# A change to a kernel

A Trainium2 kernel in raw Bass. Each change is traced through the code before it is run; then its result is given, and at the end why.

## The inputs

From the reference program:

~~~python
D_MODEL = 2048
BATCH = 1
SEQ = 256
DEPTH = 1
DEC_BATCH = 1
DEC_SEQ = 64
PAST_LEN = 512
CHUNK = 64
Q_BLOCK = 128
EPS = 1e-6
NEG_INF = -1e30
D_FF = 5632
DA_HEADS = 8
DA_HALF = 64
DA_HEAD_DIM = 2 * DA_HALF
DA_WIDTH = DA_HEADS * DA_HEAD_DIM
MLA_HEADS = 8
Q_LORA = 512
KV_LORA = 256
QK_NOPE = 128
QK_ROPE = 64
QK_HEAD = QK_NOPE + QK_ROPE
V_HEAD = 128
MLA_WIDTH = MLA_HEADS * V_HEAD
MIX_WIDTH = DA_WIDTH + MLA_WIDTH
IN_COLS = 3 * DA_WIDTH + Q_LORA + KV_LORA + QK_ROPE
ROPE_THETA = 10000.0
kernel_name = "hymba_diffattn_mla_macaron_stream"
_drawn_inputs = setup_inputs
def setup_inputs(seed: int = 0) -> dict:
    key = jax.random.key(seed)
    ks = jax.random.split(key, 32)
    f32 = jnp.float32
    L = DEPTH
    def nrm(k, shape, scale=1.0):
        return jax.random.normal(k, shape, f32) * scale
    def gain(k, n):
        return 1.0 + 0.05 * nrm(k, (L, n))
    return {
        "x_prompt": nrm(ks[0], (BATCH, SEQ, D_MODEL)),
        "x_sample": nrm(ks[1], (DEC_BATCH, DEC_SEQ, D_MODEL)),
        "cache_da_k": nrm(ks[2], (L, DEC_BATCH, PAST_LEN, DA_HEADS, DA_HEAD_DIM)),
        "cache_da_v": nrm(ks[3], (L, DEC_BATCH, PAST_LEN, DA_HEADS, DA_HEAD_DIM)),
        "cache_mla_ckv": nrm(ks[4], (L, DEC_BATCH, PAST_LEN, KV_LORA)),
        "cache_mla_krope": nrm(ks[5], (L, DEC_BATCH, PAST_LEN, QK_ROPE)),
        "ffn1_norm": gain(ks[6], D_MODEL),
        "ffn1_w_gate": nrm(ks[7], (L, D_MODEL, D_FF), D_MODEL ** -0.5),
        "ffn1_w_up": nrm(ks[8], (L, D_MODEL, D_FF), D_MODEL ** -0.5),
        "ffn1_w_down": nrm(ks[9], (L, D_FF, D_MODEL), D_FF ** -0.5),
        "mix_norm": gain(ks[10], D_MODEL),
        "w_in": nrm(ks[11], (L, D_MODEL, IN_COLS), D_MODEL ** -0.5),
        "da_lambda_q1": nrm(ks[12], (L, DA_HALF), 0.1),
        "da_lambda_k1": nrm(ks[13], (L, DA_HALF), 0.1),
        "da_lambda_q2": nrm(ks[14], (L, DA_HALF), 0.1),
        "da_lambda_k2": nrm(ks[15], (L, DA_HALF), 0.1),
        "da_subln": gain(ks[16], DA_HEAD_DIM),
        "mla_q_norm": gain(ks[17], Q_LORA),
        "mla_w_uq": nrm(ks[18], (L, Q_LORA, MLA_HEADS * QK_HEAD), Q_LORA ** -0.5),
        "mla_kv_norm": gain(ks[19], KV_LORA),
        "mla_w_ukv": nrm(ks[20], (L, KV_LORA, MLA_HEADS * (QK_NOPE + V_HEAD)), KV_LORA ** -0.5),
        "w_out": nrm(ks[21], (L, MIX_WIDTH, D_MODEL), MIX_WIDTH ** -0.5),
        "ffn2_norm": gain(ks[22], D_MODEL),
        "ffn2_w_gate": nrm(ks[23], (L, D_MODEL, D_FF), D_MODEL ** -0.5),
        "ffn2_w_up": nrm(ks[24], (L, D_MODEL, D_FF), D_MODEL ** -0.5),
        "ffn2_w_down": nrm(ks[25], (L, D_FF, D_MODEL), D_FF ** -0.5),
        "final_norm": 1.0 + 0.05 * nrm(ks[26], (D_MODEL,)),
    }
def setup_inputs(seed=0):
    import zlib
    import numpy as np
    out = dict(_drawn_inputs(seed))
    spreads = {}
    factors = {'cache_mla_krope': 2.711, 'da_lambda_q2': 8.0, 'mla_q_norm': 8.0, 'ffn2_norm': 3.25}
    for name, (base, spread) in spreads.items():
        noise = np.random.default_rng([zlib.crc32(name.encode()), seed]).standard_normal(out[name].shape)
        drawn = base * np.exp(spread * noise) if base else spread * noise
        out[name] = jnp.asarray(drawn.astype(out[name].dtype))
    for name, factor in factors.items():
        out[name] = (out[name] * factor).astype(out[name].dtype)
    return out
~~~

## The kernel

This version passes the check below. Parts that the changes do not touch are left out, as marked.

~~~python
from contextlib import ExitStack
import numpy as np
import concourse.bass as bass
from concourse import mybir
F32 = mybir.dt.float32
F32R = mybir.dt.float32r
ALU = mybir.AluOpType
ACT = mybir.ActivationFunctionType
AX_X = mybir.AxisListType.X
P = 128
D = 2048
KT = D // P
SEQ = 256
DEC = 64
T = SEQ + DEC
PAST = 512
CHUNK = 64
KEYS = PAST + DEC
F = 5632
UC = 512
UK = 4
PARTS = F // UC
HEADS = 8
DH = 128
HALF = 64
QL = 512
KVL = 256
ROPE = 64
QKH = DH + ROPE
# ... lines 30 to 36 stand in the diff
BIG = 1e30
SLOPES = [2.0 ** (-8.0 * (i + 1) / HEADS) for i in range(HEADS)]
HB = 4
RAW_SLOTS = 4
SPLIT_SLOTS = 2
TOK = [(0, P), (P, P), (SEQ, DEC)]
NTOK = T + PAST
Y_JOBS = [(j, t, r0, rows) for j in range(4) for t, (r0, rows) in enumerate(TOK)]
C_ID, C_STACK, C_SWAP = 0, 128, 192
C_COS, C_SIN, C_DIST, C_DISTS, C_ALL = 320, 640, 960, 1344, 1920
G_F1, G_MIX, G_F2, G_FIN, G_SUB, G_Q, G_KV, G_ALL = 0, 16, 32, 48, 64, 65, 69, 71
FFN_UNITS, FFN_GROUPS = 12 * PARTS, 6 * PARTS
U_Z = FFN_UNITS
U_OA = U_Z + 32
# ... lines 51 to 57 left out
GR_Z = FFN_GROUPS
GR_OA = GR_Z + 8
# ... lines 60 to 63 left out
GR_OB = GR_OA3 + 1
GR_F2 = GR_OB + 8
H_STEPS = PARTS - 1 + 4
Z_COLS = [0, 1024, 2048, 512, 1536, 2560, 3072, 3584]
Z_WIDTH = [UC] * 7 + [KVL + ROPE]
Z_TILE = [3, 0, 1, 2]
W_ALL = 15488
X_TOK, S_ROWS, S_LROWS = 0, 11904, 12032
F_GS, F_H, F_SQ, F_ACC, F_V, F_T = 6144, 7424, 8704, 9984, 11264, 11584
D_QT, D_KT, D_VTOK, D_CKT, D_CV, D_P, D_AT, D_P3, D_CST, D_O0 = (
    0, 1280, 2560, 4096, 6144, 8192, 11008, 12032, 12160, 14208)
D_VT, D_KTOK, D_O1, D_QD = D_CST, D_VTOK, D_P, D_CST + 1280
SQ = 32
M_QN, M_QR, M_KN, M_WUV, M_VM, M_KR, M_P, M_AT = 0, 2560, 3840, 5120, 7168, 10752, 11584, 12992
# ... lines 78 to 83 stand in the diff
J_UKT, J_K, J_QABS, J_V = (0, 1), (2, 3, 5, 6), 4, (7, 8)
PW, DPW = 1344, 1408
PH = SEQ + P
SEGS = [(0, SEQ), (PH, SEQ), (SEQ, P), (PH + SEQ, P), (2 * PH, KEYS)]
KV_COLS = [(0, 0, KVL + ROPE), (KVL + ROPE, KVL, ROPE)]
Y_TOK = 0
Y_FIRST = 8
def build(nc, x_prompt, x_sample, cache_k, cache_v, cache_ckv, cache_kr,
          ffn1_norm, ffn1_gate, ffn1_up, ffn1_down, mix_norm, w_in,
          lq1, lk1, lq2, lk2, da_subln, q_norm, w_uq, kv_norm, w_ukv, w_out,
          ffn2_norm, ffn2_gate, ffn2_up, ffn2_down, final_norm, table,
          y_prompt, y_sample, k_prompt, v_prompt, ckv_prompt, kr_prompt,
          k_sample, v_sample, ckv_sample, kr_sample):
    ctx = ExitStack()
    with ctx:
        def sb(name, shape, dt):
            return ctx.enter_context(nc.sbuf_tensor(name, shape, dt))
        def sem(name):
            return ctx.enter_context(nc.semaphore(name))
# ... lines 103 to 110 left out
        work = sb("work", [P, W_ALL], F32)
# ... lines 112 to 120 left out
        ps = ctx.enter_context(nc.psum_tensor("ps", [P, 8, 512], F32))
        ident = tab[:, C_ID:C_ID + P]
# ... lines 123 to 136 left out
        cc_in = sem("cc_in")
# ... lines 138 to 142 left out
        unit_used = sem("unit_used")
        drained = sem("drained")
# ... lines 145 to 157 left out
        sq_added = sem("sq_added")
        norm_folded = sem("norm_folded")
        sum_ready = sem("sum_ready")
        mean_ready = sem("mean_ready")
        root_ready = sem("root_ready")
        rstd_ready = sem("rstd_ready")
        silu_done = sem("silu_done")
        gate_scaled = sem("gate_scaled")
        up_tile = sem("up_tile")
        h_tile = sem("h_tile")
        h_hi_done = sem("h_hi_done")
        h_lo_done = sem("h_lo_done")
        job_ready = sem("job_ready")
# ... lines 171 to 176 stand in the diff
        biased = sem("biased")
        max_ready = sem("max_ready")
        exp_done = sem("exp_done")
        rows_ready = sem("rows_ready")
        prompt_ready = sem("prompt_ready")
        at_ready = sem("at_ready")
        at_copied = sem("at_copied")
        fill_ready = sem("fill_ready")
        fill_drained = sem("fill_drained")
        pad_zero = sem("pad_zero")
        olat_ready = sem("olat_ready")
        olat_copied = sem("olat_copied")
        o_ready = sem("o_ready")
# ... lines 190 to 192 left out
        o_lo_done = sem("o_lo_done")
# ... lines 194 to 209 left out
        v_stored = sem("v_stored")
# ... lines 211 to 230 left out
        def wk(at, n, rows=slice(0, P)):
            return work[rows, at:at + n]
        def wk3(at, a, b, rows=slice(0, P)):
            return work[rows, at:at + a * b].rearrange("p (a b) -> p a b", a=a)
        def p_at(h):
            return D_P3 if h % HB == HB - 1 else D_P + DPW * (h % 2)
        def x_part(q, t):
            r0, rows = TOK[t]
            cols = slice(UC * q, UC * q + UC)
            return x_prompt[0, r0:r0 + rows, cols] if t < 2 else x_sample[0, :, cols]
        def x_tokens(q, t):
            return wk(X_TOK + t * D + UC * q, UC, slice(0, TOK[t][1]))
# ... lines 243 to 246 left out
            return (y_prompt[0, r0:r0 + rows, UC * j:UC * j + UC] if t < 2
                    else y_sample[0, :, UC * j:UC * j + UC])
        def y_tokens(n):
            j, t, r0, rows = Y_JOBS[n]
            return wk(Y_TOK + t * D + UC * j, UC, slice(0, rows))
        def last_sq(m):
            return F_GS + T * m if m < 3 else F_H
        def y_bank(n):
            return (0, 1, 2, 4, 5, 6, 7)[n % 7]
        def bank4(g):
            h = 4 * (g % 2)
            return ps[:, h:h + 4, 0:T]
        def half_free(g):
            return g - 1
# ... lines 261 to 271 stand in the diff
            return (4, 5, 6, 7, 3)[j] if j < J_K[2] else turned_half(HEADS + 2 * hb) + (0, 1, 2, 0)[j - J_K[2]]
        def ctok_at(t):
            return M_CTOK + T * t if t < 2 else M_CTNEW
        def pair_half(hb):
            return 4 * hb
        def turned_half(c):
            hb, second = (c - HEADS) // 2, c % 2
            return pair_half(hb) if second else 4 - pair_half(hb)
        def fill_bank(k):
            return 4 - pair_half(k // 4) + 3
        def over(ap, n):
            return ap.unsqueeze(1).to_broadcast([ap.shape[0], n, ap.shape[1]])
        def raw_value(n, i=0):
            more = sum(u <= n and u % RAW_SLOTS == n % RAW_SLOTS for u in range(U_UQ, U_UQ + 3))
# ... lines 286 to 297 left out
        def squares(at, n, fb, h):
            part = wk(at, HB * SQ * n, slice(SQ * fb, SQ * fb + SQ))
            return part.rearrange("p (h b j) -> p h b j", h=HB, j=SQ)[:, h, :, :]
        def square_rows(dram, hf, fb, h):
            return dram[0, 0].rearrange("(b i) h d -> i h b d", i=SQ)[:, HB * hf + h, :, SQ * fb:SQ * fb + SQ]
        block = ctx.enter_context(nc.Block())
        @block.sync
        def _(sp):
            def load(n, i, src, width=UC):
                if n >= RAW_SLOTS:
                    sp.wait_ge(lo_done, n - RAW_SLOTS + 1 + 12 * i)
                if n - RAW_SLOTS in U_UKV:
                    sp.wait_ge(job_ready, JOB_KV + JOB_HB * U_UKV.index(n - RAW_SLOTS) + J_UKT[1] + 1)
# ... lines 311 to 359 left out
            def cache_load(hf):
                for h in range(HB):
                    for fb in range(4):
                        sp.dma_start(squares(D_CST, PAST // SQ, fb, h),
                                     square_rows(cache_k, hf, fb, h)).then_inc(ck_in, 16)
            for z in range(8):
# ... lines 366 to 369 left out
                if z == 4:
                    sp.wait_ge(at_ready, HB)
                    sp.wait_ge(job_drained, 3)
# ... lines 373 to 385 left out
            for j in range(3):
                n = U_UQ + j
                sp.wait_ge(lo_done, n - RAW_SLOTS + 1)
                for k in range(UK):
                    dst = raw[:, n % RAW_SLOTS, UC * k:UC * k + UC]
                    if j == 0:
                        dst = dst.rearrange("p (h c) -> p h c", c=ROPE)
# ... lines 393 to 400 left out
            for k in range(2):
                sp.dma_start(wk3(M_WUV + HEADS * DH * k, HEADS, DH),
# ... lines 403 to 416 left out
            sp.wait_ge(v_stored, 16 * 6)
            sp.wait_ge(ctok_stored, 16 * 6)
        @block.gpsimd
        def _(pool):
            pool.memset(ones[:, :], 1.0).then_inc(ones_set, 1)
            pool.wait_ge(raw_in[0], 16)
            for c, v in enumerate((lq1, lq2, lk1, lk2)):
                pool.dma_start(wk(S_LROWS, HALF, slice(c, c + 1)), v).then_inc(lam_in, 16)
            for col, g, n in ((G_MIX, mix_norm[0], KT), (G_F2, ffn2_norm[0], KT), (G_FIN, final_norm, KT),
                              (G_SUB, da_subln[0], 1), (G_Q, q_norm[0], 4), (G_KV, kv_norm[0], 2)):
                pool.dma_start(wk(S_ROWS, P, slice(col, col + n)),
# ... lines 428 to 435 left out
            def scale_gate(f, i):
                pool.wait_ge(silu_done, PARTS * f + 1 + i)
                pool.tensor_tensor(wk3(F_GS, 4, T), wk3(F_GS, 4, T), R4, ALU.mult).then_inc(gate_scaled, 1)
            def store_tokens(at, width, col, dst_prompt, dst_sample, stored):
                for t, (r0, rows) in enumerate(TOK):
                    dst = (dst_prompt[r0:r0 + rows, col:col + width] if t < 2
                           else dst_sample[:, col:col + width])
                    pool.dma_start(dst, wk(at[t], width, slice(0, rows))).then_inc(stored, 16)
# ... lines 444 to 446 left out
            def mix_traffic():
                for hf in range(2):
                    cols = slice(UC * hf, UC * hf + UC)
# ... lines 450 to 452 left out
                        pool.wait_ge(n_out, 1)
                    pool.dma_start(wk3(D_CV, 4, UC), cv[:, :, cols]).then_inc(cv_in, 16)
                    pool.wait_ge(ktok_ready, hf + 1)
                    for fb in range(4):
                        for h in range(HB):
                            pool.dma_start(square_rows(k_prompt, hf, fb, h),
                                           squares(D_KTOK, T // SQ, fb, h)[:, 0:SEQ // SQ, :]).then_inc(k_stored, 16)
                        for b in range(DEC // SQ):
                            part = wk(D_KTOK, HB * T, slice(SQ * fb, SQ * fb + SQ)).rearrange("p (h c) -> p h c", h=HB)
                            pool.dma_start(k_sample[0, 0, SQ * b:SQ * b + SQ, HB * hf:HB * hf + HB, SQ * fb:SQ * fb + SQ],
                                           part[:, :, SEQ + SQ * b:SEQ + SQ * b + SQ]).then_inc(k_stored, 16)
                    pool.wait_ge(job_drained, 3 * hf + 3)
                    store_tokens([D_VTOK + UC * t for t in range(3)], UC, UC * hf, vp, vs, v_stored)
# ... lines 466 to 475 stand in the diff
                    scale_gate(f, i + 1)
                if f == 0:
                    add_squares(1)
                    mix_traffic()
                    add_squares(2)
        @block.scalar
        def _(act):
            def hi(n, i=0, cols=None):
                act.wait_ge(raw_in[n % RAW_SLOTS], raw_value(n, i))
                if n >= SPLIT_SLOTS:
                    act.wait_ge(unit_used, n - SPLIT_SLOTS + 1 + 12 * i)
                if cols is None:
                    act.copy(w_hi[:, n % SPLIT_SLOTS, :], raw[:, n % RAW_SLOTS, :]).then_inc(hi_done, 1)
# ... lines 489 to 511 left out
            def ffn(f, u0, g0):
                def silu(i):
                    act.wait_ge(drained, (g0 + 3 + 6 * (i - 1)) if not isinstance(i, int) else (g0 + 1))
                    act.activation(wk(F_GS, 4 * T), wk(F_GS, 4 * T), ACT.Silu).then_inc(silu_done, 1)
                def split_h(g, i):
                    act.wait_ge(drained, g + 1 + 6 * i)
# ... lines 518 to 568 left out
                for k in range(4):
                    if k < 3:
                        act.wait_ge(h_tile, 3 * (PARTS * (f + 1) - 1) + k + 1)
                    else:
                        act.wait_ge(drained, g0 + FFN_GROUPS - 4)
                    act.copy(h_hi[:, T * k:T * k + T], wk(F_H + T * k, T)).then_inc(h_hi_done, 1)
                def last_steps(q):
                    act.wait_ge(drained, g0 + FFN_GROUPS - 4 + q + 1)
# ... lines 577 to 613 left out
            def out_steps(q):
                act.wait_ge(drained, GR_OB + 4 + q + 1)
# ... lines 616 to 619 left out
            act.dma_start(wk(S_ROWS, P, slice(0, KT)),
# ... lines 621 to 625 left out
            def first_part_hi(n, k):
# ... lines 627 to 632 left out
                cols = slice(UC * k, UC * k + UC)
                act.copy(w_hi[:, n % SPLIT_SLOTS, cols], raw[:, n, cols]).then_inc(first_hi if k < UK - 1 else hi_done, 1)
            def sum_x(t):
# ... lines 636 to 642 left out
                act.activation(wk(F_SQ, D, slice(0, rows)), wk(X_TOK + t * D, D, slice(0, rows)), ACT.Square,
# ... lines 644 to 676 left out
            def drain_job(n, dst, src):
                act.wait_ge(job_ready, n + 1)
                act.copy(dst, src).then_inc(job_drained, 1)
# ... lines 680 to 692 left out
            def job_steps(hf, j):
                if j == 2:
                    act.wait_ge(qd_zero, hf + 1)
                    act.wait_ge(drained, GR_Z + 3 * hf + 1)
                    for half in range(2):
                        d = slice(HALF * half, HALF * half + HALF)
                        last = act.copy(wk3(D_QD, 4, P, d)[:, :, DEC * half:DEC * half + DEC],
                                        wk3(D_QT, 4, T, d)[:, :, SEQ:T])
# ... lines 701 to 703 left out
            for hf in range(2):
                for z in range(3 * hf, 3 * hf + 3):
                    z_steps(z)
                if hf == 1:
                    act.wait_ge(v_stored, 16 * 3)
                act.wait_ge(k_stored, 16 * 24 * (hf + 1))
                for t, (r0, rows) in enumerate(TOK):
                    n = 3 * hf + t
                    drain_job(n, wk(D_VTOK + UC * t, UC), ps[:, job_bank(n), :])
# ... lines 713 to 726 left out
                da_copy(h0 + 3)
                act.wait_ge(o_copied, h0 + HB)
                act.activation(wk(D_KT, 4 * T), wk(D_QT, 4 * T), ACT.Square).then_inc(n_sq, 1)
            def o_hi(hf, at):
                act.wait_ge(n_out, hf + 1)
                act.wait_ge(unit_used, U_Z + 28 + hf + 1)
                act.copy(mov_hi[:, 4 * hf:4 * hf + 4, :].rearrange("p a b -> p (a b)"),
                         wk(at, 4 * T)).then_inc(o_hi_done, 1)
            def latent_steps(j):
                if j == 1:
                    o_hi(0, D_O0)
                if j == 2:
                    act.wait_ge(drained, GR_Z + 7)
# ... lines 740 to 746 stand in the diff
            next_hi(U_OA)
# ... lines 748 to 756 stand in the diff
            act.copy(h_hi[:, 0:4 * T], wk(M_CQ, 4 * T)).then_inc(n_hi, 1)
            next_hi(U_OA + 3)
            for t, (r0, rows) in enumerate(TOK):
                n = JOB_CTOK + t
                drain_job(n, wk(ctok_at(t), T, slice(0, rows)), ps[0:rows, job_bank(n), 0:T])
            act.wait_ge(job_drained, JOB_CTOK + 3)
            for t, (r0, rows) in enumerate(TOK):
                dc = ckv_prompt[0, 0, r0:r0 + rows, :] if t < 2 else ckv_sample[0, 0]
                dk = kr_prompt[0, 0, r0:r0 + rows, :] if t < 2 else kr_sample[0, 0]
                at = ctok_at(t)
                act.dma_start(dc, wk(at, KVL, slice(0, rows))).then_inc(ctok_stored, 16)
                act.dma_start(dk, wk(at + KVL, ROPE, slice(0, rows))).then_inc(ctok_stored, 16)
            for j in range(3):
# ... lines 770 to 772 left out
            act.copy(latents(h_hi)[:, :, 0:SEQ], wk3(M_CKV, 2, T)[:, :, 0:SEQ]).then_inc(n_hi, 1)
            act.copy(wk3(M_CNEW, 2, DEC), wk3(M_CKV, 2, T)[:, :, SEQ:T]).then_inc(n_hi, 1)
# ... lines 775 to 778 left out
            def mla_copy(c):
                act.wait_ge(at_ready, c + 1)
                b = turned_half(c)
                act.copy(wk3(M_AT, 2, 384), ps[:, b:b + 2, 0:384])
# ... lines 783 to 792 left out
            for hb in range(2):
                jk, c0 = JOB_KV + JOB_HB * hb, HEADS + 2 * hb
                def drain_k(hh):
                    n = jk + J_K[hh]
                    drain_job(n, wk(M_KN + SEQ * hh, SEQ), ps[:, job_bank(n), 0:SEQ])
                def drain_v(t):
                    n = jk + J_V[t]
                    drain_job(n, wk(M_VM + UC * t, UC), ps[:, job_bank(n), :])
                for a in range(2):
                    drain_job(jk + J_UKT[a], wk(M_WUKT + UC * a, UC), ps[:, job_bank(jk + J_UKT[a]), :])
# ... lines 803 to 808 left out
                drain_job(jk + J_QABS, wk(M_QABS, UC), ps[:, job_bank(jk + J_QABS), :])
# ... lines 810 to 844 left out
        def _(dve):
# ... lines 846 to 887 left out
            def ffn(f, u0, g0):
                def drain_gate(s, i, g):
                    dve.wait_ge(unit_used, s + 1 + 12 * i)
                    dve.tensor_tensor(wk3(F_GS, 4, T), bank4(g), R4, ALU.mult).then_inc(drained, 1)
                def drain_up_tile(i, k):
# ... lines 893 to 898 left out
                    dve.tensor_tensor(wk(F_H + T * k, T), bank4(g0 + 1)[:, k, :], wk(F_GS + T * k, T),
                                      ALU.mult).then_inc(h_tile if k < 3 else drained, 1)
# ... lines 901 to 904 left out
                def drain_down(s, i, g, q):
                    dve.wait_ge(unit_used, s + 1 + 12 * i)
                    dve.scalar_tensor_tensor(xT[:, 4 * q:4 * q + 4, :], bank4(g), 0.5, xT[:, 4 * q:4 * q + 4, :],
                                             ALU.mult, ALU.add).then_inc(drained, 1)
# ... lines 909 to 963 left out
                def last_h_low(k):
                    sl = slice(T * k, T * k + T)
# ... lines 966 to 1022 left out
            dve.memset(wk(X_TOK + 2 * D, D, slice(DEC, P)), 0.0).then_inc(x_padded, 1)
# ... lines 1024 to 1031 left out
            def first_part_lo(n, k):
                dve.wait_ge(first_hi if k < UK - 1 else hi_done, 3 * n + k + 1 if k < UK - 1 else n + 1)
                cols = slice(UC * k, UC * k + UC)
                dve.tensor_tensor(w_lo[:, n % SPLIT_SLOTS, cols], raw[:, n, cols],
                                  w_hi[:, n % SPLIT_SLOTS, cols].bitcast(F32), ALU.subtract).then_inc(first_lo if k < UK - 1 else lo_done, 1)
            def x_norm():
# ... lines 1038 to 1047 left out
                for t, (r0, rows) in enumerate(TOK):
                    last = dve.tensor_scalar(wk(F_ACC + P * t, P, slice(0, rows)), ones[0:rows, :],
# ... lines 1050 to 1068 left out
            def z_drain(z, dst, tiles=4):
                dve.wait_ge(unit_used, U_Z + 4 * z + 4)
                to, src, r = wk3(dst, tiles, T), bank4(GR_Z + z)[:, 0:tiles, :], over(rstd[:, :], tiles)
                if z in (0, 3):
                    dve.scalar_tensor_tensor(to, src, DA_SCALE, r, ALU.mult, ALU.mult).then_inc(drained, 1)
                else:
                    dve.tensor_tensor(to, src, r, ALU.mult).then_inc(drained, 1)
            def z_steps(z, before=None):
                for j in range(4):
# ... lines 1078 to 1081 left out
                    if z == 0 and j == 2:
                        norm_mean(1, 4 * ((GR_Z + 1) % 2))
# ... lines 1084 to 1100 left out
            def turn_cache(hf):
                dve.wait_ge(ck_in, 16 * 16 * (hf + 1))
                dve.transpose(wk(D_CKT, HB * PAST), wk(D_CST, HB * PAST)).then_inc(ckt_ready, 1)
                dve.wait_ge(ckt_ready, hf + 1)
                dve.memset(wk(D_QD, UC), 0.0).then_inc(qd_zero, 1)
            def turn_keys(hf):
                dve.wait_ge(drained, GR_Z + 3 * hf + 2)
                if hf == 1:
                    dve.wait_ge(v_stored, 16 * 3)
# ... lines 1110 to 1121 left out
            def bias_and_max(h):
# ... lines 1123 to 1130 left out
                dve.scalar_tensor_tensor(wk3(p, 2, PH), over(tab[:, C_DIST:C_DIST + PH], 2), -SLOPES[h],
                                         ps[:, b:b + 2, 0:PH], ALU.mult, ALU.add)
                dve.scalar_tensor_tensor(wk(p + 768, PAST), tab[:, C_DISTS:C_DISTS + PAST], -SLOPES[h],
                                         ps[:, b + 2, :], ALU.mult, ALU.add)
                dve.scalar_tensor_tensor(wk(p + 768 + PAST, DEC), tab[:, C_DISTS + PAST:C_DISTS + KEYS], -SLOPES[h],
# ... lines 1136 to 1138 left out
                pairs = wk3(p, 2, PH)
# ... lines 1140 to 1142 left out
            def da_norm(hf, j):
                if j == 1:
                    dve.wait_ge(n_sum, hf + 1)
                    dve.tensor_scalar(wk3(D_CKT, 4, T), ps[:, 4 * hf:4 * hf + 4, 0:T], 1.0 / DH, EPS, ALU.mult,
# ... lines 1147 to 1211 left out
            def o_lo(hf, at):
                dve.wait_ge(o_hi_done, hf + 1)
                sl = slice(4 * hf, 4 * hf + 4)
                dve.tensor_tensor(mov_lo[:, sl, :].rearrange("p a b -> p (a b)"), wk(at, 4 * T),
                                  mov_hi[:, sl, :].rearrange("p a b -> p (a b)").bitcast(F32),
                                  ALU.subtract).then_inc(o_lo_done, 1)
# ... lines 1218 to 1233 left out
                for j in range(tiles):
                    last = dve.scalar_tensor_tensor(wk(at + T * j, T), wk(at + T * j, T),
                                                    gains[:, col + j:col + j + 1], y, ALU.mult, ALU.mult)
                last.then_inc(n_out, 1)
            def latent_steps(j):
                if j == 2:
                    latent_fold(3, M_SQ, 4)
                    o_lo(0, D_O0)
                    o_lo(1, D_O1)
                    latent_mean(3, 0, 4)
            def drain_out(s, g, c):
                dve.wait_ge(unit_used, s + 1)
                dve.tensor_tensor(xT[:, 4 * c:4 * c + 4, :], bank4(g), xT[:, 4 * c:4 * c + 4, :],
                                  ALU.add).then_inc(drained, 1)
            z_steps(6)
            z_steps(7, M_CQ)
            z_drain(7, M_CKV, 3)
            cos, sin = tab[:, C_COS:C_COS + T], tab[:, C_SIN:C_SIN + T]
            latent_root(3)
            latent_fold(4, M_SQ2, 2)
            next_lo(U_OA)
            latent_scale(M_CQ, 4, G_Q)
            dve.wait_ge(swap_ready, 1)
            dve.tensor_tensor(wk(M_RT, T), wk(M_KRAW, T), cos, ALU.mult)
            link(dve.tensor_tensor(wk(M_RT + T, T), ps[:, 6, 0:T], sin, ALU.mult))
            dve.tensor_tensor(wk(M_KR, T), wk(M_RT, T), wk(M_RT + T, T), ALU.add).then_inc(roped, 1)
            latent_mean(4, 7, 2)
            next_lo(U_OA + 1)
            latent_root(4)
            latent_scale(M_CKV, 2, G_KV)
            drain_out(U_OA + 1, GR_OA, 0)
            next_lo(U_OA + 2)
            dve.wait_ge(n_hi, 1)
            dve.tensor_tensor(h_lo[:, 0:4 * T], wk(M_CQ, 4 * T), h_hi[:, 0:4 * T].bitcast(F32),
# ... lines 1268 to 1273 stand in the diff
                dve.tensor_copy(wk3((M_QR, M_QN, M_QN + 4 * T)[j], 4, T), bank4(GR_UQ + j)).then_inc(drained, 1)
            next_lo(U_OA2)
            dve.wait_ge(o_lo_done, 2)
            dve.memset(wk(M_CTNEW, KVL, slice(DEC, P)), 0.0).then_inc(pad_zero, 1)
            link(dve.memset(wk(M_QRD, 4 * P), 0.0))
            dve.wait_ge(swap_ready, 2)
            dve.tensor_tensor(wk3(M_RT, 4, T), bank4(GR_ROPE), over(sin, 4), ALU.mult).then_inc(drained, 1)
            link(dve.tensor_tensor(wk3(M_QR, 4, T), wk3(M_QR, 4, T), over(cos, 4), ALU.mult))
            dve.wait_ge(drained, GR_ROPE + 1)
            link(dve.tensor_tensor(wk(M_QR, 4 * T), wk(M_QR, 4 * T), wk(M_RT, 4 * T), ALU.add))
            for half in range(2):
                d = slice(ROPE * half, ROPE * half + ROPE)
                last = dve.tensor_copy(wk3(M_QRD, 4, P, d)[:, :, DEC * half:DEC * half + DEC],
                                       wk3(M_QR, 4, T, d)[:, :, SEQ:T])
            last.then_inc(roped, 1)
            dve.memset(wk(M_P + PW, P - DEC), 0.0).then_inc(pad_zero, 1)
            dve.wait_ge(n_hi, 2)
            dve.tensor_tensor(latents(h_lo)[:, :, 0:SEQ], wk3(M_CKV, 2, T)[:, :, 0:SEQ],
# ... lines 1292 to 1308 left out
            def drain_fill(k):
                dve.wait_ge(fill_ready, k + 1)
                x = xT[:, 12 + k % 4, :]
                dve.tensor_tensor(x, ps[:, fill_bank(k), 0:T], x, ALU.add).then_inc(
                    fill_drained if k < 7 else drained, 1)
            def mla_o_lo(c):
                dve.wait_ge(o_hi_done, c - HEADS + 3)
                j, b = 2 * c - HEADS, turned_half(c)
                dve.tensor_tensor(mov_lo[:, j:j + 2, :], ps[:, b:b + 2, 0:T], mov_hi[:, j:j + 2, :].bitcast(F32),
                                  ALU.subtract).then_inc(o_lo_done, 1)
# ... lines 1319 to 1357 left out
        def _(pe):
# ... lines 1359 to 1362 left out
            def unit(n, i, g, gi, moving, first, last, tiles=4, tile_ready=None, frees=False, between=None,
# ... lines 1364 to 1366 left out
                if first and g >= 2:
                    pe.wait_ge(drained, half_free(g) + gi)
# ... lines 1369 to 1391 left out
            def from_x(u, i, g, gi, e=None, tile_done=None):
                for q in range(4):
                    if e is not None:
                        pe.wait_ge(mov_lo_done, 4 * (e - 1) + q + 1)
                        if q == 3:
                            pe.wait_ge(drained, g)
# ... lines 1398 to 1423 left out
            def spread_rstd():
                pe.wait_ge(x_copied, KT)
                pe.wait_ge(x_rstd, 1)
                for t, (r0, rows) in enumerate(TOK):
                    ins = pe.matmul(ps[:, 4, r0:r0 + rows], wk(F_ACC + P * t, P, slice(0, rows)),
# ... lines 1429 to 1431 left out
                pe.transpose(ps[:, 5, 0:G_ALL], wk(S_ROWS, P, slice(0, G_ALL)),
                             tab[0:G_ALL, 0:G_ALL]).then_inc(gains_turned, 1)
                pe.wait_ge(lam_in, 16 * 4)
                pe.transpose(ps[0:HALF, 6, 0:4], wk(S_LROWS, HALF, slice(0, 4)), tab[0:4, 0:4]).then_inc(gains_turned, 1)
# ... lines 1436 to 1461 left out
            def turn_tile(j, t):
                r0 = TOK[t][0]
                return pe.transpose(ps[:, x_bank(j), r0:r0 + P], wk(X_TOK + t * D + P * j, P), ident)
# ... lines 1465 to 1469 left out
            pe.transpose(ps[:, 0, 0:KT], wk(S_ROWS, P, slice(0, KT)), tab[0:KT, 0:KT]).then_inc(gains_turned, 1)
# ... lines 1471 to 1485 left out
            def z_tile(z, q, k0, k1):
                n = U_Z + 4 * z + q
                if k0 == 0:
                    pe.wait_ge(lo_done, n + 1)
                out = bank4(GR_Z + z)[:, Z_TILE[q], :]
                for k in range(k0, k1):
                    w = (w_hi[:, n % SPLIT_SLOTS, P * k:P * k + P], w_lo[:, n % SPLIT_SLOTS, P * k:P * k + P])
                    ins = triple(out, w, (mov_hi[:, k, :], mov_lo[:, k, :]), k == 0, k == KT - 1)
                if k1 == KT:
                    ins.then_inc(unit_used, 1)
            def z_unit(z, q):
                g = GR_Z + z
                if z == 0:
                    pe.wait_ge(mov_lo_done, q + 1)
                    if q == 3:
                        pe.wait_ge(drained, g)
# ... lines 1502 to 1507 left out
                    pe.wait_ge(n_mean, z // 3)
                if z in (3, 6):
                    z_tile(z, q, 0, KT)
                else:
                    unit(U_Z + 4 * z + q, 0, g, 0, mov(q), q == 0, q == 3, 4 if z < 7 else 3,
                         between={4: lambda: latent_sum(3, 0, M_SQ)} if z == 7 and q == 3 else None)
                if z == 1 and q == 0:
                    pe.wait_ge(drained, GR_Z + 1)
                    pe.wait_ge(lam_sq, 1)
                    pe.matmul(ps[:, 0, 0:2], ones[0:HALF, :], lamin[:, 4:6], start=True, stop=True).then_inc(lam_sum, 1)
                if z in (3, 6) and q == 1:
                    pe.wait_ge(n_sq, z // 3)
                    for a in range(4):
# ... lines 1521 to 1532 stand in the diff
            def latent_sum(k, bank, at):
                pe.wait_ge(n_folded, k - 2)
                pe.matmul(ps[:, bank, 0:T], ones[:, :], wk(at, T), start=True, stop=True).then_inc(n_sum, 1)
            for hf in range(2):
                z_group(3 * hf, 1 if hf else 0)
                z_group(3 * hf + 1)
# ... lines 1539 to 1544 stand in the diff
                                               wk(at + T * hh + r0, P), ident)
                        ins.then_inc(job_ready, 1)
                def da_scores(h):
                    if h > HB * hf:
                        pe.wait_ge(biased, h)
                    hh, b = h % HB, scores_half(hf)
                    qd = wk(D_QD + P * hh, P)
                    pe.matmul(ps[:, b + 2, :], qd, wk(D_CKT + PAST * hh, PAST), start=True, stop=True)
                    pe.matmul(ps[:, b, PH:PH + DEC], qd, wk(D_KT + T * hh + SEQ, DEC), start=True, stop=True)
                    for at, rows, keys in ((0, slice(P, SEQ), SEQ), (SEQ, slice(0, P), P)):
                        for half in range(2):
                            d = slice(HALF * half, HALF * half + HALF)
                            q, k = wk(D_QT + T * hh, T, d), wk(D_KT + T * hh, T, d)
                            ins = pe.matmul(ps[:, b + half, at:at + keys], q[:, rows], k[:, 0:keys],
# ... lines 1559 to 1563 left out
                pe.wait_ge(drained, GR_Z + 3 * hf + 2)
# ... lines 1565 to 1568 left out
                def da_transpose(h):
                    pe.wait_ge(prompt_ready, h + 1)
                    p = p_at(h)
                    for col, at in ((0, SEQ), (P, 0), (SEQ, P)):
                        pe.transpose(ps[:, 4 * hf, col:col + P], wk(p + at, P), ident)
                    pe.wait_ge(rows_ready, h + 1)
                    for kt in range(4):
                        pe.transpose(ps[:, 4 * hf + 1, P * kt:P * kt + P], wk(p + 768 + P * kt, P), ident)
                    pe.transpose(ps[:, 4 * hf, 384:512], wk(p + 768 + PAST, P), ident).then_inc(at_ready, 1)
                def da_values(h):
                    pe.wait_ge(at_copied, h + 1)
                    if h == HB * hf:
                        pe.wait_ge(job_drained, 3 * hf + 3)
                        pe.wait_ge(cv_in, 16 * (hf + 1))
                    if h >= 2:
                        pe.wait_ge(o_copied, h - 1)
                    out = ps[:, 4 * hf + 2 + h % 2, :]
                    hd = P * (h % HB)
                    pe.matmul(out[:, 0:SEQ], wk(D_VTOK + hd, P), wk(D_AT, SEQ), start=True, stop=False)
                    pe.matmul(out[:, P:SEQ], wk(D_VTOK + UC + hd, P), wk(D_AT + SEQ, P), start=False, stop=True)
                    for kt in range(4):
                        pe.matmul(out[:, SEQ:SEQ + P], wk(D_CV + UC * kt + hd, P), wk(D_AT + 384 + P * kt, P),
                                  start=(kt == 0), stop=False)
                    pe.matmul(out[:, SEQ:SEQ + P], wk(D_VTOK + 2 * UC + hd, P), wk(D_AT + 896, P),
                              start=False, stop=True).then_inc(o_ready, 1)
                h0 = HB * hf
                da_scores(h0 + 1)
# ... lines 1596 to 1606 stand in the diff
                z_tile(3 * hf + 3, 0, 8, 10)
                da_transpose(h0 + 2)
                z_tile(3 * hf + 3, 0, 10, 13)
                da_values(h0 + 2)
                da_transpose(h0 + 3)
                z_tile(3 * hf + 3, 0, 13, 16)
                da_values(h0 + 3)
                pe.wait_ge(biased, h0 + HB)
            z_group(6, 1)
            z_group(7)
            def out_unit(n, g, q, first=True, last=True, frees=False, between=None):
# ... lines 1618 to 1638 stand in the diff
            for t, (r0, rows) in enumerate(TOK):
                b = job_bank(JOB_CTOK + t)
                for a in range(2):
                    pe.transpose(ps[0:rows, b, P * a:P * a + P], wk(M_CKV + T * a + r0, rows), ident)
                pe.matmul(ps[0:rows, b, KVL:KVL + ROPE], wk(M_KR + r0, rows), tab[:, C_ID:C_ID + ROPE],
                          start=True, stop=True).then_inc(job_ready, 1)
            out_unit(U_OA + 3, GR_OA + 1, 1, first=False)
            pe.wait_ge(job_drained, JOB_CTOK + 3)
            pe.wait_ge(n_lo, 1)
            for j in range(3):
                unit(U_UQ + j, 0, GR_UQ + j, 0, hidden, True, True)
            pe.wait_ge(drained, GR_UQ + 2)
            for a in range(4):
                ins = pe.matmul(bank4(GR_ROPE)[:, a, :], swap, wk(M_QR + T * a, T), start=True, stop=True)
            ins.then_inc(swap_ready, 1)
            for q in range(2):
                out_unit(U_OA2 + q, GR_OA2, q, q == 0, q == 1)
            pe.wait_ge(roped, 2)
# ... lines 1657 to 1662 stand in the diff
                if pr % 2:
                    pe.wait_ge(exp_done, c)
                    pe.wait_ge(job_drained, jk + J_K[3] + 1)
                else:
                    pe.wait_ge(job_drained, jk + J_K[1] + 1)
                blocks = ((0, slice(P, SEQ), slice(0, SEQ)), (SEQ, slice(0, P), slice(0, P)))
                def qn(half, q):
                    return wk(M_QN + T * (2 * pr + half), T)[:, q]
                def kn(half, k):
                    return wk(M_KN + SEQ * (2 * (pr % 2) + half), SEQ)[:, k]
                def qabs(k):
                    return wk(M_QABS + 2 * P * k + P * (pr % 2), P)
                for half in range(2):
                    for at, q, k in blocks:
                        pe.matmul(ps[:, b + half, at:at + k.stop], qn(half, q), kn(half, k), start=(at == 0), stop=False,
                                  skip_group_check=True)
                for at, q, k in blocks:
                    for half in range(2):
                        d = slice(64 * half, 64 * half + 64)
                        pe.matmul(ps[:, b + half, at:at + k.stop], wk(M_QR + T * pr, T, d)[:, q],
                                  wk(M_KR, NTOK, d)[:, k], start=False, stop=True, skip_group_check=True)
                if pr % 2 == 0:
                    pe.wait_ge(job_drained, jk + J_QABS + 1)
                qrd = wk(M_QRD + P * pr, P)
                for bank, width, lat, kr in ((2, PAST, M_CCT, M_KR + T), (3, DEC, M_CNEW, M_KR + SEQ)):
# ... lines 1688 to 1691 left out
            def mla_transpose(c):
                pe.wait_ge(rows_ready, c + 1)
                b = turned_half(c)
                for half in range(2):
                    for col, at in ((0, PH * half + SEQ), (P, PH * half), (SEQ, PH * half + P)):
                        pe.transpose(ps[:, b + half, col:col + P], wk(M_P + at, P), ident)
                for kt in range(4):
                    pe.transpose(ps[:, b + 2, P * kt:P * kt + P], wk(M_P + 768 + P * kt, P), ident)
                pe.transpose(ps[:, b, 384:512], wk(M_P + 768 + PAST, P), ident).then_inc(at_ready, 1)
            def mla_values(c):
                pe.wait_ge(at_copied, c + 1)
                b = turned_half(c)
                for k in range(2):
                    for kt in range(4):
                        pe.matmul(ps[:, b + 2, P * k:P * k + P], wk(M_CCKV + KVL * kt + P * k, P),
                                  wk(M_AT + 768 + P * kt, P), start=(kt == 0), stop=False)
# ... lines 1708 to 1710 left out
                for half in range(2):
                    out = ps[:, b + half, :]
                    hd = P * (2 * ((c - HEADS) % 2) + half)
                    at = M_AT + 384 * half
                    pe.matmul(out[:, 0:SEQ], wk(M_VM + hd, P), wk(at, SEQ), start=True, stop=False)
                    pe.matmul(out[:, P:SEQ], wk(M_VM + UC + hd, P), wk(at + SEQ, P), start=False, stop=True)
            def mla_lifted(c):
# ... lines 1718 to 1720 left out
                for half in range(2):
                    hd = P * (2 * (c - HEADS) + half)
                    for k in range(2):
                        ins = pe.matmul(ps[:, b + half, SEQ:T], wk(M_WUV + HEADS * DH * k + hd, P),
                                        wk(M_OLAT + P * k + DEC * half, DEC), start=(k == 0), stop=(k == 1))
                ins.then_inc(o_ready, 1)
            for hb in range(2):
                n = U_UKV[hb]
                jk, c0 = JOB_KV + JOB_HB * hb, HEADS + 2 * hb
                pe.wait_ge(lo_done, n + 1)
                if hb == 0:
                    pe.wait_ge(drained, GR_ROPE + 1)
                else:
                    pe.wait_ge(o_lo_done, 3)
# ... lines 1735 to 1737 left out
                def ukt_job(a):
                    j = jk + J_UKT[a]
                    for hh in range(2):
                        for k in range(2):
                            ins = pe.transpose(ps[:, job_bank(j), 2 * P * hh + P * k:2 * P * hh + P * k + P],
                                               raw[:, n % RAW_SLOTS, 1024 * k + 256 * (2 * a + hh):
                                                   1024 * k + 256 * (2 * a + hh) + P], ident)
                    ins.then_inc(job_ready, 1)
                def key_job(hh):
# ... lines 1747 to 1749 left out
                    if hh == 2 and hb == 1:
                        pe.wait_ge(o_lo_done, 4)
                    for k in range(2):
                        c = (latents(h_hi)[:, k, 0:SEQ], latents(h_lo)[:, k, 0:SEQ])
                        ins = triple(ps[:, job_bank(j), 0:SEQ], wslice(k, hh), c, k == 0, k == 1)
                        if hb == 1 and hh == 0 and k == 0:
                            ins.then_inc(unit_used, 1)
                    ins.then_inc(job_ready, 1)
                def lowered_queries():
                    j = jk + J_QABS
                    if hb == 0:
                        pe.wait_ge(drained, GR_OA2 + 1)
                    pe.wait_ge(job_drained, jk + J_UKT[1] + 1)
                    for hh in range(HB):
                        for k in range(2):
                            ins = pe.matmul(ps[:, job_bank(j), 2 * P * k + DEC * hh:2 * P * k + DEC * hh + DEC],
                                            wk(M_WUKT + 2 * P * hh + P * k, P),
                                            wk(M_QN + T * (HB * hb + hh) + SEQ, DEC), start=True, stop=True)
                    ins.then_inc(job_ready, 1)
                def value_job(t):
                    j, t0 = jk + J_V[t], P * t
                    if t == 1:
                        pe.wait_ge(job_drained, jk + J_K[2] + 1)
                    for k in range(2):
# ... lines 1774 to 1776 left out
                        out = ps[:, job_bank(j), :].rearrange("p (h c) -> p h c", h=4)
                        ins = triple(out, c, wv, k == 0, k == 1)
                    ins.then_inc(job_ready, 1)
# ... lines 1780 to 1806 left out
                pe.wait_ge(job_drained, jk + JOB_HB)
# ... lines 1808 to 1815 left out
            pe.wait_ge(o_lo_done, 5)
            pe.wait_ge(drained, GR_OA3 + 1)
            for j in range(8):
                if j == 1:
                    pe.wait_ge(o_lo_done, 6)
# ... lines 1821 to 1823 left out
            def y_job(n):
# ... lines 1825 to 1827 left out
                for a in range(4):
                    ins = pe.transpose(ps[0:rows, y_bank(n), P * a:P * a + P], xT[:, 4 * j + a, r0:r0 + rows], ident)
# ... lines 1830 to 1850 left out
def constants():
    f = np.float32
    p = np.arange(P)
    pos = np.concatenate([np.arange(SEQ), PAST + np.arange(DEC)]).astype(f)
    half = ROPE // 2
    inv = (ROPE_THETA ** (-np.arange(half) / half)).astype(f)
    ang = pos[None, :] * inv[p % half][:, None]
    sign = np.where(p % ROPE < half, -1.0, 1.0)[:, None]
    q1, k1 = (P + p)[:, None], np.arange(SEQ)[None, :]
    dist = np.where(k1 // CHUNK <= q1 // CHUNK, np.abs(q1 - k1), BIG)
    dists = np.abs(PAST + (p % DEC)[:, None] - np.arange(KEYS)[None, :])
    stack = p[:, None] % HALF == np.arange(HALF)[None, :]
    swap = (p[:, None] ^ half) == p[None, :]
# ... lines 1864 to 1870 left out
_OUTS = [(1, SEQ, D), (1, DEC, D),
         (1, 1, SEQ, HEADS, DH), (1, 1, SEQ, HEADS, DH), (1, 1, SEQ, KVL), (1, 1, SEQ, ROPE),
         (1, 1, DEC, HEADS, DH), (1, 1, DEC, HEADS, DH), (1, 1, DEC, KVL), (1, 1, DEC, ROPE)]
# ... lines 1874 to 1884 left out
~~~

## The check

Each version is built for the chip and then run in the instruction-level simulator with its race detector on. The run must end, and the outputs must be finite and agree with the reference within bounds. A version can fail by a data race, a semaphore race, a deadlock, NaN or inf, wrong values, a read of memory that it has not written, or a refusal by the build. The simulator fills memory that was never written with NaN and refuses most reads of bytes that still belong to an earlier tile. The race detector takes semaphore waits and drains, with what follows from them, as order. Queue order serves between TensorE's matmuls and transposes, except in the row-tile case below; on another engine it does not order a compute instruction's write after an earlier compute instruction's read, whatever the distance. It also counts as data races, when nothing orders them, two engines on one PSUM bank and 32-partition quadrant, reads included; two matmuls from different row tiles of one tiling mode into one bank and quadrant; and two Pool instructions in which different Q7 cores both read or both write the same 16 partitions, the cores being counted from each operand's start partition. A wait on an engine's compute instruction covers its earlier compute instructions. Most reads of SBUF or PSUM bytes last written under another tensor's name are refused, padding included.

## Change 1, to the kernel above

~~~diff
--- before.py
+++ after.py
@@ -30,7 +30,7 @@
 ROPE_THETA = 10000.0
 EPS = 1e-6
 LAM_INIT = 0.2
-JOB_CC, JOB_CTOK, JOB_KV = 6, 9, 12
+JOB_CTOK, JOB_KV = 6, 9
 DA_SCALE = HALF ** -0.5
 MLA_SCALE = QKH ** -0.5
 NEG = -1e30
@@ -78,6 +78,7 @@
 M_CQ, M_CKV, M_KRAW, M_SQ, M_V, M_Y, M_T, M_CTOK = 0, 3840, 4480, 4800, 6080, 6400, 6720, 11584
 M_QABS, M_QRD = 14400, 14976
 M_SQ2, M_CCT, M_CCKV, M_CKR, M_RT = 7168, 8704, 9728, 12608, 13120
+M_CST = 2560
 M_WUKT, M_OLAT = M_P, M_AT + 768
 M_CNEW, M_CTNEW = 8192, 8320
 JOB_HB = 9
@@ -171,6 +172,7 @@
         job_drained = sem("job_drained")
         ckt_ready = sem("ckt_ready")
         ktok_ready = sem("ktok_ready")
+        cct_ready = sem("cct_ready")
         qd_zero = sem("qd_zero")
         qd_set = sem("qd_set")
         scores_ready = sem("scores_ready")
@@ -261,11 +263,9 @@
         def scores_half(hf):
             return 4 * (1 - hf)
         def job_bank(n):
-            if n < JOB_CC:
+            if n < JOB_CTOK:
                 hf, t = n // 3, n % 3
                 return 4 * hf + (2, 3, 2)[t]
-            if n < JOB_CTOK:
-                return (1, 4, 5)[n - JOB_CC]
             if n < JOB_KV:
                 return n - JOB_CTOK
             hb, j = (n - JOB_KV) // JOB_HB, (n - JOB_KV) % JOB_HB
@@ -466,10 +466,15 @@
                 pool.wait_ge(o_copied, 8)
                 pool.dma_start(wk3(M_CCKV, 4, KVL),
                              cache_ckv[0, 0].rearrange("(k p) c -> p k c", p=P)).then_inc(cc_in, 16)
-                kr_src = cache_kr[0, 0].rearrange("(k p) c -> p k c", p=P)
-                for half in range(2):
-                    pool.dma_start(wk3(M_CKR, 4, P)[:, :, ROPE * half:ROPE * half + ROPE],
-                                 kr_src).then_inc(cc_in, 16)
+                pool.wait_ge(v_stored, 16 * 6)
+                kr_src = cache_kr[0, 0].rearrange("(b i) d -> i b d", i=SQ)
+                c_src = cache_ckv[0, 0].rearrange("(b i) c -> i b c", i=SQ)
+                for a in range(P // SQ):
+                    rows, d = slice(SQ * a, SQ * a + SQ), SQ * (a % 2)
+                    pool.dma_start(wk3(M_CKR, PAST // SQ, SQ, rows), kr_src[:, :, d:d + SQ]).then_inc(cc_in, 16)
+                    for k in range(2):
+                        pool.dma_start(wk3(M_CST + PAST * k, PAST // SQ, SQ, rows),
+                                       c_src[:, :, P * k + SQ * a:P * k + SQ * a + SQ]).then_inc(cc_in, 16)
             for f in range(2):
                 scale_gate(f, 0)
                 with pool.Fori(0, PARTS - 1) as i:
@@ -740,7 +745,6 @@
                     act.activation(wk(M_SQ, 4 * T), wk(M_CQ, 4 * T), ACT.Square).then_inc(n_sq, 1)
                     o_hi(1, D_O1)
                 if j == 3:
-                    drain_job(JOB_CC, wk(M_KR + T, PAST), ps[:, job_bank(JOB_CC), :])
                     norm_root(3, M_V, M_Y, T)
             z_steps(6)
             z_steps(7)
@@ -748,9 +752,6 @@
             act.wait_ge(drained, GR_Z + 8)
             act.activation(wk(M_SQ2, 2 * T), wk(M_CKV, 2 * T), ACT.Square).then_inc(n_sq, 1)
             next_hi(U_OA + 1)
-            act.wait_ge(o_lo_done, 2)
-            for a in range(2):
-                drain_job(JOB_CC + 1 + a, wk(M_CCT + PAST * a, PAST), ps[:, job_bank(JOB_CC + 1 + a), :])
             norm_root(4, M_V, M_Y, T)
             next_hi(U_OA + 2)
             act.wait_ge(n_out, 3)
@@ -1268,6 +1269,9 @@
                               ALU.subtract).then_inc(n_lo, 1)
             next_lo(U_OA + 3)
             drain_out(U_OA + 3, GR_OA + 1, 1)
+            dve.wait_ge(cc_in, 16 * 13)
+            dve.transpose(wk(M_KR + T, PAST), wk(M_CKR, PAST))
+            dve.transpose(wk(M_CCT, 2 * PAST), wk(M_CST, 2 * PAST)).then_inc(cct_ready, 1)
             for j in range(3):
                 next_lo(U_UQ + j)
                 dve.wait_ge(unit_used, U_UQ + j + 1)
@@ -1521,12 +1525,6 @@
                         ins = pe.matmul(ps[:, 4 * (z // 3 - 1) + a, 0:T], ones[:, :], wk(D_KT + T * a, T),
                                         start=True, stop=True)
                     ins.then_inc(n_sum, 1)
-                if z == 7 and q == 2:
-                    pe.wait_ge(drained, GR_Z + 7)
-                    pe.wait_ge(cc_in, 16 * 3)
-                    for kt in range(4):
-                        ins = pe.transpose(ps[:, job_bank(JOB_CC), P * kt:P * kt + P], wk(M_CKR + P * kt, P), ident)
-                    ins.then_inc(job_ready, 1)
             def z_group(z, q0=0):
                 for q in range(q0, 4):
                     z_unit(z, q)
@@ -1539,6 +1537,7 @@
                 def turn_tokens(n0, at):
                     for t, (r0, _) in enumerate(TOK):
                         if t == 2:
+                            z_tile(3 * hf + 3, 0, 0, 2)
                             pe.wait_ge(job_drained, n0 + 1)
                         for hh in range(HB):
                             ins = pe.transpose(ps[:, job_bank(n0 + t), P * hh:P * hh + P],
@@ -1596,11 +1595,11 @@
                 pe.wait_ge(drained, GR_Z + 3 * hf + 3)
                 turn_tokens(3 * hf, D_VT)
                 da_transpose(h0)
-                z_tile(3 * hf + 3, 0, 0, 2)
+                z_tile(3 * hf + 3, 0, 2, 3)
                 da_scores(h0 + 2)
                 da_values(h0)
                 da_scores(h0 + 3)
-                z_tile(3 * hf + 3, 0, 2, 5)
+                z_tile(3 * hf + 3, 0, 3, 5)
                 da_transpose(h0 + 1)
                 z_tile(3 * hf + 3, 0, 5, 8)
                 da_values(h0 + 1)
@@ -1618,21 +1617,14 @@
                 unit(n, 0, g, 0, mov(q), first, last, frees=frees, between=between)
             swap = tab[:, C_SWAP:C_SWAP + P]
             pe.wait_ge(n_mean, 3)
-            pe.wait_ge(job_drained, JOB_CC + 1)
             pe.wait_ge(o_lo_done, 2)
             out_unit(U_OA, GR_OA, 0, last=False)
             pe.wait_ge(drained, GR_Z + 8)
             pe.matmul(ps[:, 6, 0:T], swap, wk(M_KRAW, T), start=True, stop=True).then_inc(swap_ready, 1)
             latent_sum(4, 7, M_SQ2)
-            for a in range(2):
-                for kt in range(4):
-                    ins = pe.transpose(ps[:, job_bank(JOB_CC + 1 + a), P * kt:P * kt + P],
-                                       wk(M_CCKV + KVL * kt + P * a, P), ident)
-                ins.then_inc(job_ready, 1)
             out_unit(U_OA + 1, GR_OA, 1, first=False)
             pe.wait_ge(n_mean, 4)
             pe.wait_ge(roped, 1)
-            pe.wait_ge(job_drained, JOB_CTOK)
             out_unit(U_OA + 2, GR_OA + 1, 0, last=False)
             pe.wait_ge(drained, GR_OA + 1)
             pe.wait_ge(n_out, 4)
@@ -1657,6 +1649,7 @@
             pe.wait_ge(n_lo, 2)
             pe.wait_ge(n_hi, 3)
             pe.wait_ge(pad_zero, 2)
+            pe.wait_ge(cct_ready, 1)
             def mla_scores(c):
                 hb, pr = (c - HEADS) // 2, c - HEADS
                 jk, b = JOB_KV + JOB_HB * hb, pair_half(hb)
~~~

### Trace

**Step 1. Hunks in order.**
- Constants: `JOB_CC` goes; `JOB_CTOK, JOB_KV` become 6, 9.
- `M_CST = 2560` is new: 2*PAST = 1024 columns, 2560..3584 of `work`.
- New semaphore `cct_ready`.
- `job_bank`: the CC banks (1, 4, 5) go.
- Pool: a wait on `v_stored` 96, then 12 square DMAs into `M_CKR` and `M_CST`; `cc_in` now totals 13*16.
- ACT: three drains and one `o_lo_done` wait go.
- DVE: a wait on `cc_in` 208, two transposes, `cct_ready`.
- PE: the CC transposes and their waits go (`drained` GR_Z+7, `cc_in`, two on `job_drained`).
- PE: `z_tile(3*hf+3, 0, 0, 2)` moves into `turn_tokens` at t == 2; later pieces become 2..3 and 3..5.
- PE: `cct_ready` 1 before `mla_scores`.

**Step 2. Job numbers.** V tokens take jobs 0..5, CTOK 6..8, KV from 9. PE increments `job_ready` 3+3+3 = 9 times before the first KV job, and ACT drains as many. `job_bank(6..8)` gives 0, 1, 2 as before. SP's `JOB_KV + JOB_HB * ...` follows the constant, and `if z == 4` waits for 3, unaffected. The numbering agrees.

**Step 3. Do the squares transpose to the right place?** A VectorE transpose works in separate 32×32 blocks, per the Trainium skill's VectorE page, so out[32a+i, 32b+j] = in[32a+j, 32b+i]. For kr, a=0: d=0, and in[j, 32b+i] = kr[32b+j, i]; out[i, 32b+j] is kr[32b+j, i]. For a=3: d=32, rows 96..127, giving dims 32..63 of the second copy. That matches the two stacked 64-row copies which `M_KR` needs. For c, k=1, a=3: source columns 224..256, result rows 96..127 at `M_CCT`+512, so dim 224+i, which is 128k+p. Each side is [32, 16, 32]. `turn_cache` uses the same fp32 transpose form on 2048 columns. Values are right.

**Step 4. The count.** One DMA for `M_CCKV`, then 4*(1+2) = 12: 13*16 = 208. `dve.wait_ge(cc_in, 16 * 13)` is the full total, so DMAs sharing the semaphore cannot satisfy it early. `M_CCKV`, read by PE in `mla_values`, is covered through DVE's `cct_ready`.

**Step 5. Is 2560..3584 free when the DMAs write it?** It lies in `D_VTOK` (2560..4096), which is also `D_KTOK`. Readers are the V stores, PE `da_values`, and earlier the K stores. The V stores are 3 per half, and `pool.wait_ge(v_stored, 16 * 6)` covers them. For the matmuls, `o_copied` 8 follows `o_ready` 8. K stores precede ACT's V drains by `act.wait_ge(k_stored, 16 * 24 * (hf + 1))`. Nearby later writes are `M_CQ` 0..1280, `M_CKV` 3840..4480, `M_KRAW` 4480..4800 and `M_SQ` from 4800: none overlap.

**Step 6. Does `M_QR` overwrite the staging too early?** UQ j=0 writes 2560..3840 from DVE, after DVE's transpose read 2560..3584. Queue order does not serve on this engine for a write after a read. Between them stand `next_lo(U_UQ)` and `dve.wait_ge(unit_used, U_UQ + j + 1)`. If PE's unit uses that `w_lo`, its completion follows a DVE instruction later than the transposes. The `lo_done` wait inside `unit` is left out; `z_tile` prints its form. With that chain the read is ordered.

**Step 7. `M_CCT` 8704..9728 overlaps `D_O1` 8192..9472.** ACT's `o_lo_done` wait is gone, but the writer is now DVE. `drain_out(U_OA + 1...)` waits for a unit that PE issues after `pe.wait_ge(o_lo_done, 2)`, and `o_lo` itself waits for `o_hi_done`. Both readers are ordered before the transpose. ACT's CTOK drain at 8320 lies in `D_O1` too; its `job_ready` comes from PE after that same wait.

**Step 8. `M_KR`+T, 11072..11584, lies in `D_AT` (11008..12032).** `da_values` reads end before `o_copied` 8, which precedes `cc_in`. `M_CKR` 12608..13120 is later touched by the `M_P + PW` memset (12928..12992) on DVE; the UQ `unit_used` waits come between. `M_RT` begins at 13120 and only touches the end. PE's first use of the new rows is in `mla_scores`, after `pe.wait_ge(cct_ready, 1)`; the single increment, on the second transpose, covers the first.

**Step 9. Removed PE waits and PSUM.** `GR_OA` is 74, banks 0..3; bank 1 no longer holds CC data. Bank 0 holds `latent_sum(3, 0, ...)`, closed by `pe.wait_ge(n_mean, 3)`. Without the `drained` GR_Z+7 wait in z 7, does that sum overwrite z 6 in bank 0? It waits `n_folded`, whose fold needs squares of the drained `M_CQ`, so z 6 has been read. Group 75 uses banks 4..7: the swap in 6 is closed by `roped` 1, the sum in 7 by `n_mean` 4. CTOK banks 0..2 are released by `pe.wait_ge(job_drained, JOB_CTOK + 3)` before UQ.

**Step 10. The moved `z_tile`.** Pieces are 0–2, 2–3, 3–5, 5–8, 8–10, 10–13, 13–16: all 16 once, start at 0. hf=0: z=3, group 69, tile 3, bank 7; scores use 4..6, jobs use 2, 3, 2. hf=1: z=6, group 72, bank 3; scores 0..2, jobs 6, 7, 6. `pe.wait_ge(drained, GR_Z + 3 * hf + 3)` stands before `turn_tokens`, so the earlier group in that bank has been drained. No conflict.

**Step 11. Can its `lo_done` wait deadlock?** PE now waits for `lo_done` U_Z+13 (hf=0) before job 2's transposes. ACT drains jobs 0, 1, 2 in one loop, so if the high half of unit U_Z+12 came after that loop, ACT would wait for job 2 and PE for ACT. Its resources are ready: the slot needs `unit_used` U_Z+11, done in z 2, and raw slot reuse needs `lo_done` U_Z+9. The place where ACT and DVE issue that split (in `z_steps`, or after the drain loop) is left out, so this stays possible but unshown. The printed lines show no cycle.

**Step 12. Does the Pool or DVE wait hang?** `v_stored` 96 comes from stores Pool has already issued. DVE's `cc_in` wait depends only on `o_copied` 8 and those stores, both before it. No cycle there.

**Step 13. Weighing.** The riskiest new access is the staging at 2560..3584, closed by `pool.wait_ge(v_stored, 16 * 6)` before and, if the chain of step 6 holds, the `unit_used` wait after. The one open risk is the earlier `lo_done` wait of step 11. On the printed lines the version is expected to pass; a deadlock would be the first alternative.

Verdict before the run: it passes the check (chance of passing: 75 in 100).

### Result

The version failed with a data race.

~~~text
RaceCondition: Single-core race (core 0)
WRITE(work) without proper synchronization with prior op READ(work) that updates v_stored to 96, but this WRITE only waited on v_stored >= 48. The prior op is SDMA packets on SWDGE queue 0 (qPoolDynamic) engines 0,1,2,3,4,5,6,7,8,9,10,11,12,13,14,15 (#65 on engine 0).
Prior Instruction I-569 :  PL DMACopy out=[dt.float32@out_7_set+512:[[1024, 64], [1, 512]]] in=[dt.float32@work_set+3584:[[15488, 64], [1, 512]]] queue=qPoolDynamic mode=Copy oob_is_err=True cce_op=AluOpType.bypass single_packet=False ant_dge_precooked=False  update:S[v_stored]+=16
Current Instruction I-2107 : DVE TensorTensor wait:S[unit_used]>=164 out=[dt.float32@work_set+3840:[[15488, 128], [1, 960]]] in=[dt.float32@ps_set+2048:[[4096, 128], [512, 3], [1, 320]], dt.float32@rstd_set:[[320, 128], [0, 3], [1, 320]]] op=AluOpType.mult  update:S[drained]++1
~~~

## Why change 1 failed

Another version passed the same check. Against the failing version:

~~~diff
--- before.py
+++ after.py
@@ -1248,6 +1248,7 @@
                                   ALU.add).then_inc(drained, 1)
             z_steps(6)
             z_steps(7, M_CQ)
+            dve.wait_ge(v_stored, 16 * 6)
             z_drain(7, M_CKV, 3)
             cos, sin = tab[:, C_COS:C_COS + T], tab[:, C_SIN:C_SIN + T]
             latent_root(3)
@@ -1274,6 +1275,8 @@
             dve.transpose(wk(M_CCT, 2 * PAST), wk(M_CST, 2 * PAST)).then_inc(cct_ready, 1)
             for j in range(3):
                 next_lo(U_UQ + j)
+                if j == 0:
+                    dve.wait_ge(cct_ready, 1)
                 dve.wait_ge(unit_used, U_UQ + j + 1)
                 dve.tensor_copy(wk3((M_QR, M_QN, M_QN + 4 * T)[j], 4, T), bank4(GR_UQ + j)).then_inc(drained, 1)
             next_lo(U_OA2)
~~~

`store_tokens([D_VTOK + UC * t for t in range(3)], UC, UC * hf, vp, vs, v_stored)` reads columns 3584..4096 for hf = 1, t = 2; this sixth store brings `v_stored` to 96. `z_drain(7, M_CKV, 3)` writes three tiles of 320 columns, 3840..4800. They share 3840..4096 on 64 rows. DVE's wait is `unit_used` 132 + 32 = 164, and it has waited only for `v_stored` 48, in `turn_keys`.

In the passing kernel the order most likely came from the removed `pe.wait_ge(cc_in, 16 * 3)` at `z == 7 and q == 2`. Those `cc_in` loads follow the V stores on the same Pool queue. The Trainium skill's DMA page says that a later descriptor's completion on one engine's queue guarantees that an earlier one has finished reading, and that under SWDGE all 16 engines post the increment. PE then issued the q = 3 unit, whose `unit_used` releases the drain. The new `cc_in` wait stands on DVE after the drain.

`dve.wait_ge(v_stored, 16 * 6)` directly before `z_drain(7, M_CKV, 3)` cures it. A chip has no order here either: a late store would send latent values to `v_sample`. How often that would happen was not run.

The trace in hindsight. Steps 9 and 5 asked too narrowly, so step 13's claim that step 11 was "the one open risk" was false. Step 9, "Removed PE waits and PSUM", asked only what the deleted waits had protected in PSUM, so SBUF ordering carried through `pe.wait_ge(cc_in, 16 * 3)` was never examined. Step 5 listed `D_VTOK` (2560..4096) and `M_CKV` 3840..4480 and ended "none overlap", because it compared the later writes with the new staging 2560..3584 alone. The two printed ranges meet in 3840..4096.

Looking for DVE's own wait on the last V store gives only `dve.wait_ge(v_stored, 16 * 3)`. The new `pool.wait_ge(v_stored, 16 * 6)` reaches DVE through `cc_in` only after `z_drain(7, M_CKV, 3)`. That was visible before the run.

Step 6 also took it that `next_lo(U_UQ)` splits the unit whose `unit_used` is then awaited. That helper is not printed, so the closing claim was not established. The passing version also adds `dve.wait_ge(cct_ready, 1)` there; no run shown tells whether that second wait was needed.

To carry over. When a change deletes a wait on a DMA semaphore, list also the earlier DMAs on that queue whose reads its completion covered, and check each later SBUF writer of those source bytes for another wait.
